# A change to a kernel

A Trainium2 kernel in raw Bass. Each change is traced through the code before it is run; then its result is given, and at the end why.

## The inputs

From the reference program:

~~~python
D_MODEL = 1024
BATCH = 1
SEQ = 256
DEPTH = 1
CTX_LEN = 256
GRID_W = 64
EPS = 1e-6
HG_HEADS = 4
HG_DK = 128
HG_DV = 128
HG_KDIM = HG_HEADS * HG_DK
HG_WIDTH = HG_HEADS * HG_DV
CHUNK = 32
HY_WIDTH = 512
HY_SHORT = 3
HY_EMB = 33
HY_FILTER_HIDDEN = 64
HY_FILTER_SCALE = 0.05
HY_DECAY_TARGET = 1e-2
HY_FAST_PCT = 0.3
HY_SLOW_PCT = 1.5
SPLIT_POINTS = (HG_KDIM, 2 * HG_KDIM, 3 * HG_KDIM, 3 * HG_KDIM + HG_WIDTH,
                3 * HG_KDIM + 2 * HG_WIDTH, 3 * HG_KDIM + 2 * HG_WIDTH + 3 * HY_WIDTH)
IN_WIDTH = 3 * HG_KDIM + 2 * HG_WIDTH + 3 * HY_WIDTH + 2 * D_MODEL
N_GROUPS = 4
EXPERTS_PER_GROUP = 8
TOP_K = 2
D_EXPERT = 512
F32 = jnp.float32
DEPTH_2 = 2
N_RET_HEADS = 4
RET_HEAD_DIM = 128
N_GLA_HEADS = 4
GLA_KEY_DIM = 64
GLA_VAL_DIM = 128
GLA_GATE_RANK = 16
GLA_GATE_NORM = 16.0
D_FF = 4 * D_MODEL
CHUNK_2 = 64
ROPE_BASE = 10000.0
LN2 = 0.6931471805599453
RET_W = N_RET_HEADS * RET_HEAD_DIM
GLA_K = N_GLA_HEADS * GLA_KEY_DIM
MIX_W = RET_W + GLA_V
def setup_inputs(seed=0):
    out = dict(first_inputs(seed))
    for name, value in second_inputs(seed + 1).items():
        if name != "x":
            out[name + "_2"] = value
    return out
def setup_inputs(seed=0):
    import zlib
    import numpy as np
    out = dict(_drawn_inputs(seed))
    spreads = {}
    factors = {'ctx': 8.0,
     'c_ctx': 8.0,
     'ada_b': 3.046,
     'norm1_g': 3.208,
     'hgrn_lb': 4.907,
     'hgrn_norm_g': 6.71,
     'hy_conv_b': 8.0,
     'hy_filt_b1': 3.816,
     'hy_filt_freq1': 5.273,
     'hy_filt_freq2': 6.138,
     'moe_router_g_b': 28.287,
     'moe_router_e_b': 24.729,
     'norm1_g_2': 4.085,
     'gla_gate_b_2': 3.722,
     'gla_norm_g_2': 8.0,
     'norm2_g_2': 4.344,
     'final_g_2': 2.712,
     'norm2_g': 2.979}
    for name, (base, spread) in spreads.items():
        noise = np.random.default_rng([zlib.crc32(name.encode()), seed]).standard_normal(out[name].shape)
        drawn = base * np.exp(spread * noise) if base else spread * noise
        out[name] = jnp.asarray(drawn.astype(out[name].dtype))
    for name, factor in factors.items():
        out[name] = (out[name] * factor).astype(out[name].dtype)
    return out
~~~

## The kernel

This version passes the check below. Parts that the changes do not touch are left out, as marked.

~~~python
from contextlib import ExitStack
import numpy as np
# ... lines 3 to 8 stand in the diff
AX = mybir.AxisListType
P = 128
D = 1024
KT = D // P
L = 256
# ... lines 14 to 21 left out
FT = FE // P
# ... lines 23 to 31 left out
RING = 4
# ... lines 33 to 112 left out
def build(nc, T, out):
    ctx = ExitStack()
    with ctx:
        def sb(name, shape, dt=F32):
            return ctx.enter_context(nc.sbuf_tensor(name, shape, dt))
        sems = {}
        def S(name):
# ... lines 120 to 128 stand in the diff
        silc = sb("silc", [P, 2, KT, 2])
        mod = sb("mod", [P, 3, 48, 2])
        gsc = sb("gsc", [P, 3, 2, KT, 2])
        RS = sb("RS", [P, 2 * L])
# ... lines 133 to 140 stand in the diff
        full = [ctx.enter_context(nc.semaphore(f"full{s}")) for s in range(RING)]
        used = S("ring_used")
        out_sem = S("out_stored")
        def vec(name, a=0, n=1):
            lo = VOFF[name][0] + a
            return vecs[:, lo:lo + n]
# ... lines 147 to 152 stand in the diff
        NMOE = 3 * NX
        L0 = MOE + NMOE
        MLP0 = L0 + 10
        L1 = MLP0 + 32
        MLP1 = L1 + 10
        END = MLP1 + 16
        WIN_ORDER = [1, 0, 3, 2, 4, 5, 6, 7, 8, 9, 10, 11]
        ADA_COLS = 384
        def cols(w, a, n):
            return w[:, bass.ds(a, n)].rearrange("(k p) n -> p k n", p=P)
# ... lines 163 to 173 stand in the diff
            def load(n, src, dst, loop=None):
                if loop is not None or n >= RING:
                    sp.wait_ge(used, (0 if loop is None else loop) + (n - RING + 1))
                sp.dma_start(dst, src).then_inc(full[n % RING], 16)
            for n in range(RING):
                load(n, cols(T["ada_w"], n * 512, 512), as_cols(n))
            with sp.Fori(1, 3) as i:
                for u in range(RING):
                    load(u, cols(T["ada_w"], (i * RING + u) * 512, 512), as_cols(u), i * RING)
            for j in range(12):
                n = WIN + 2 * j
                load(n, cols(T["w_in"], WIN_ORDER[j] * 512, 512), as_cols(n))
                load(n + 1, cols(T["ada_w_2"][0], j * 512, 512), as_cols(n + 1))
            load(MERGE, rows(T["w_proj_a"], 0, 512), as_rows(MERGE))
            load(MERGE + 1, rows(T["w_proj_b"], 0, 512), as_rows(MERGE + 1))
            for j in range(2):
                n = MERGE + 2 + j
                load(n, cols(T["w_out"], j * 512, 512), as_cols(n))
            with sp.Fori(0, NX // 4) as i:
                for u in range(4):
                    for m, (name, view) in enumerate((("moe_w_gate", as_cols), ("moe_w_up", as_cols), ("moe_w_down", as_rows))):
# ... lines 195 to 197 left out
            sp.wait_ge(S("passes_known"), 1)
            more = sp.value_load(npass[0:1, 0:1])
            with sp.If(more > 0):
                sp.wait_ge(used, MOE + NMOE)
                with sp.Fori(0, more) as q:
                    with sp.Fori(0, NX) as e:
                        for m, (name, view) in enumerate((("moe_w_gate", as_cols), ("moe_w_up", as_cols), ("moe_w_down", as_rows))):
                            sp.wait_ge(S("over_begun"), q * NX + e + 1)
                            sp.dma_start(view(m), T[name][e].rearrange("(k p) n -> p k n", p=P)).then_inc(S(f"over_w{m}"), 16)
                sp.wait_ge(S("experts_done"), 1)
            for l, first, mlp in ((0, L0, MLP0), (1, L1, MLP1)):
                for j in range(7):
                    load(first + j, cols(T["w_in_2"][l], j * 512, 512), as_cols(first + j))
                load(first + 7, cols(T["w_in_2"][l], 7 * 512, 2 * RANK), as_cols(first + 7, 2 * RANK))
                for j in range(2):
                    load(first + 8 + j, cols(T["w_out_2"][l], j * 512, 512), as_cols(first + 8 + j))
                with sp.Fori(0, 4) as i:
                    n = mlp
                    per = 8 if l == 0 else 4
                    for h in range(2):
                        load(n, cols(T["w_mlp1_2"][l], (i * 2 + h) * 512, 512), as_cols(n), i * per)
                        n += 1
                        if l == 0:
                            for a in range(2):
                                load(n, cols(T["ada_w_2"][1], (i * 4 + h * 2 + a) * ADA_COLS, ADA_COLS), as_cols(n, ADA_COLS), i * per)
                                n += 1
# ... lines 224 to 230 stand in the diff
        Vn = A3(1024, 4, 512)
        Gt = A3(3072, HG_H, L)
        K2 = [A3(4096 + 4096 * d, HG_H, 2 * L) for d in range(2)]
# ... lines 234 to 242 left out
        f_tab, f_dec = A(15360 + 2048, 1024), A3(15360 + 3072, 2, 512)
        f_z, f_w1, f_w2, f_w3 = A(19456, L), A(19712, 64), A(19776, 64), A(19840, 1024)
        f_h1, f_h2, f_t = A(20864, L), A(21120, L), A(21376, L)
        f_fw = A3(15360, 2, 512)
        f_inv0 = A(16384, 1024)
# ... lines 248 to 264 left out
        mtab = A(2400, P + CAP)
# ... lines 266 to 270 left out
        RT = A(3000, 1200)
# ... lines 272 to 275 left out
        HG = A(5200, 512)
        SIL = A3(5712, FT, CAP)
        HID = A3(5968, FT, CAP)
        YS = A(6224, D)
        SWT = A(7248, L)
# ... lines 281 to 284 left out
        DT = A(14336, 512)
        GUP = A3(14848, 2, L)
        b2t = A(15360, 3204)
# ... lines 288 to 292 left out
        gmask = A(18564, 256).bitcast(I32).rearrange("p (a b) -> p a b", a=2)
        lgam = A(18820, 24)
# ... lines 295 to 297 left out
        RVD = [A(RB + 1024 + 2048 * b, 512).rearrange("p (d k v) -> p d k v", d=2, k=2) for b in range(2)]
# ... lines 299 to 305 left out
        GST = A(20896, 768).rearrange("p (n t v) -> p n t v", n=3, t=2)
        GSC = A3(21664, 16, P)
        GT1, GT2 = A3(23712, 2, 512), A3(4096, 2, 512)
# ... lines 309 to 317 stand in the diff
        @block.tensor
        def _(pe):
            pend = [False]
            tiles = [0]
            def mm(o, l, r, start=True, stop=True, inc=None):
                ins = nc.tensor.matmul(o, l, r, start=start, stop=stop, skip_group_check=True)
                if inc is not None:
                    ins.then_inc(S(inc), 1)
                elif pend[0]:
# ... lines 327 to 332 stand in the diff
                    ins.then_inc(S(inc), 1)
            def flush():
                if pend[0]:
                    pe.drain().then_inc(used, 1)
                    pend[0] = False
            def chunk_in(n, turns=0):
                pe.wait_ge(full[n % RING], 16 * (n // RING + 1) + turns)
# ... lines 340 to 348 left out
            def stat(call, n=2 * L):
                for k in range(KT):
                    pe.wait_ge(S("squares"), 8 * call + k + 1)
                    mm(ps[6][:, 0:n], ones, H[:, k, 0:n], k == 0, k == KT - 1, "sum_ready" if k == KT - 1 else None)
            def ada(n, g, par, ncols=512, turns=0, blk=1):
                o = ps[6 + par]
                chunk_in(n, turns)
                pe.wait_ge(S("ada_out"), g + 1)
                for k in range(KT):
                    mm(o[0:2, 0:ncols], silc[:, blk, k, :], as_cols(n, ncols)[:, k, :], k == 0, k == KT - 1,
                       inc="ada_rows" if k == KT - 1 else None)
                chunk_used()
            def ada_turn(g, par, ncols=512):
                pe.wait_ge(S("ada_rows_out"), g + 1)
                m = ncols // P
                for t in range(m):
                    mm(ps[6 + par][:, 2 * t:2 * t + 2], mrow[par][:, t * P:(t + 1) * P], ident[0:2, 0:2],
                       inc="ada_turned" if t == m - 1 else None)
            def filters(d):
                for tb in range(2):
                    mm(ps[1 + tb], f_h2[0:64, tb * P:(tb + 1) * P], f_w3[0:64, d * 512:(d + 1) * 512], inc="filt_nat" if tb else None)
# ... lines 370 to 379 left out
            mm(ps[0][0:64, 0:L], f_w1[0:33, :], f_z[0:33, :], inc="filt_mm")
# ... lines 381 to 384 left out
            mm(ps[0][0:64, L:2 * L], f_w2[0:64, :], f_h1[0:64, :], inc="filt_mm")
# ... lines 386 to 388 left out
            filters(0)
# ... lines 390 to 393 left out
            filters(1)
            ada_turn(3, 1)
            with pe.Fori(1, 3) as i:
# ... lines 397 to 403 left out
            pe.drain().then_inc(S("spectrum"), 1)
            phase_end(pe, "filters")
            stat(0)
            pe.wait_ge(S("normed"), 16)
# ... lines 408 to 433 left out
            for d in range(2):
# ... lines 435 to 450 left out
                for tb in range(2):
                    for h in range(HG_H):
                        mm(ps[6 + tb][:, h * P:(h + 1) * P], KM[:, h, tb * P:(tb + 1) * P], QM[:, h, tb * P:(tb + 1) * P],
                           inc="scores" if h == 3 else None)
                pe.wait_ge(S("states_out"), 8 * d + 1)
                for bi in range(2):
# ... lines 457 to 459 left out
                    for j in range(4):
                        r = slice(32 * j, 32 * j + 32)
                        for h in range(HG_H):
                            mm(ps[j][:, h * P:(h + 1) * P], KEN[r, tb * 4 + h, :], Vn[r, tb, h * P:(h + 1) * P],
                               inc="updates" if (j, h) == (3, 3) else None)
# ... lines 465 to 515 left out
            for nt in range(KT):
                o = ps[nt % 4]
                if nt >= 4:
                    pe.wait_ge(S("merged"), nt - 3)
# ... lines 520 to 523 left out
            pe.drain().then_inc(used, 1)
            pe.drain().then_inc(used, 1)
            pe.wait_ge(S("merged"), 8)
# ... lines 527 to 541 left out
            pe.wait_ge(S("normed"), 16 + 8)
# ... lines 543 to 560 left out
            def gather(buf):
                for k in range(KT):
                    for tb in range(TB):
                        mm(ps[4][:, k * CAP:(k + 1) * CAP], HN[:, tb, k * P:(k + 1) * P], SGv[:, buf, tb, :], tb == 0, tb == 1,
                           inc="gathered" if (k, tb) == (7, 1) else None)
            pe.wait_ge(S("onehot"), 1)
            gather(0)
            with pe.Fori(0, NX // 4) as i:
                for u in range(4):
                    n = MOE + 3 * u
                    pe.wait_ge(S("gather_out"), i * 4 + u + 1)
                    for m in range(2):
                        chunk_in(n + m, i * 48)
                        for nt in range(FT):
                            for k in range(KT):
                                mm(ps[5][:, m * 256 + nt * CAP:m * 256 + (nt + 1) * CAP], as_cols(n + m)[:, k, nt * P:(nt + 1) * P],
                                   HG[:, k * CAP:(k + 1) * CAP], k == 0, k == KT - 1,
                                   inc="gate_up" if (nt, k, m) == (FT - 1, KT - 1, 1) else None)
# ... lines 579 to 586 left out
                    for nb in range(2):
                        for k in range(FT):
                            mm(ps[6 + nb][o, :], HID[:, k, :], as_rows(n + 2)[:, k, nb * 512:(nb + 1) * 512], k == 0, k == FT - 1,
                               inc="down" if (nb, k) == (1, FT - 1) else None)
                    chunk_used()
                    if u % 2:
# ... lines 593 to 598 left out
                        for k in range(KT):
                            mm(ps[k // 2][:, (k % 2) * L:(k % 2 + 1) * L], YS[:, k * P:(k + 1) * P], SWT, False, False,
                               inc="scattered" if k == 7 else None)
# ... lines 602 to 604 left out
            with pe.If(more > 0):
                pe.drain().then_inc(S("over_begun"), 1)
                with pe.Fori(0, more) as q:
                    with pe.Fori(0, NX) as e:
                        g = q * NX + e
                        pe.wait_ge(S("over_onehot"), g + 1)
                        for k in range(KT):
                            for tb in range(TB):
                                mm(ps[4][:, k * CAP:(k + 1) * CAP], HN[:, tb, k * P:(k + 1) * P], SGv[:, 0, tb, :], tb == 0, tb == 1,
                                   inc="over_gathered" if (k, tb) == (7, 1) else None)
                        pe.wait_ge(S("over_gather_out"), g + 1)
                        for m in range(2):
                            pe.wait_ge(S(f"over_w{m}"), g * 16 + 16)
                            for nt in range(FT):
                                for k in range(KT):
                                    mm(ps[5][:, m * 256 + nt * CAP:m * 256 + (nt + 1) * CAP], as_cols(m)[:, k, nt * P:(nt + 1) * P],
                                       HG[:, k * CAP:(k + 1) * CAP], k == 0, k == KT - 1,
                                       inc="over_gate_up" if (nt, k, m) == (FT - 1, KT - 1, 1) else None)
# ... lines 623 to 626 left out
                        for nb in range(2):
                            for k in range(FT):
                                mm(ps[6 + nb][0:CAP, :], HID[:, k, :], as_rows(2)[:, k, nb * 512:(nb + 1) * 512], k == 0, k == FT - 1,
                                   inc="over_down" if (nb, k) == (1, FT - 1) else None)
                        pe.wait_ge(S("over_out"), g + 1)
                        for k in range(KT):
                            mm(ps[k // 2][:, (k % 2) * L:(k % 2 + 1) * L], YS[0:CAP, k * P:(k + 1) * P], SWT[0:CAP, :], False, False,
                               inc="over_begun" if k == 7 else None)
            pe.drain().then_inc(S("experts_done"), 1)
# ... lines 636 to 639 left out
            for l, first, mlp in ((0, L0, MLP0), (1, L1, MLP1)):
                W = 2 * L if l == 0 else L
                stat(ncall)
                pe.wait_ge(S("normed"), (16 + 8 + 8, 16 + 8 + 8 + 32)[l] + 16)
# ... lines 644 to 669 left out
                for m, M in enumerate((RQ, RK)):
                    for h in range(RT_H):
                        mm(ps[4 + m * 2 + h // 2][:, (h % 2) * L:(h % 2 + 1) * L], PERM, M[:, h, 0:L],
                           inc="swapped" if h % 2 else None)
                phase_end(pe, f"l{l}_in")
                for h in range(RT_H):
# ... lines 676 to 690 left out
                    for side in sides:
# ... lines 692 to 694 left out
                        for sblk in range(2):
                            mm(o, RV[:, side * 2 + sblk, h * P:(h + 1) * P], RSC[side][:, sblk, :], sblk == 0, sblk == 1 and side == 1,
                               inc="r_head" if sblk and side else None)
# ... lines 698 to 702 left out
                for h in range(RT_H):
                    mm(ps[4 + h][:, 0:W], ones, OB[:, h, 0:W], inc="r_mean")
                pe.wait_ge(S("r_sq"), 4 * (l + 1))
                for h in range(RT_H):
                    mm(ps[h][:, 0:W], ones, OQ[:, h, 0:W], inc="r_var")
# ... lines 708 to 712 left out
                for d in range(2):
                    g = 2 * l + d
                    for t in range(2):
                        mm(ps[4 + t], GUP[0:32, d, t * P:(t + 1) * P], DT[0:32, :], inc="gate_mm")
# ... lines 717 to 722 left out
                    for ch in range(nx):
                        for h in range(4):
                            r = slice(64 * (h % 2), 64 * (h % 2) + 64)
                            k = ch * 2 + h // 2
                            mm(ps[6 + h % 2][:, (k % 4) * P:(k % 4 + 1) * P], GKM[r, h // 2, ch * P:(ch + 1) * P], GQM[r, h // 2, ch * P:(ch + 1) * P],
                               inc="g_scores" if h == 3 else None)
# ... lines 729 to 732 left out
                    for n, ch in enumerate(order[:3]):
                        for h in range(4):
                            r = slice(64 * (h % 2), 64 * (h % 2) + 64)
                            mm(ps[4 + n // 2][r, (n % 2) * L + (h // 2) * P:(n % 2) * L + (h // 2 + 1) * P],
                               GKN[:, ch, h * 64:(h + 1) * 64], GV[:, ch, h * P:(h + 1) * P], inc="g_update" if h == 3 else None)
# ... lines 738 to 741 left out
                    for n, ch in enumerate(order):
# ... lines 743 to 745 left out
                        for h in range(4):
                            r = slice(64 * (h % 2), 64 * (h % 2) + 64)
# ... lines 748 to 750 left out
                pe.drain().then_inc(S("g_done"), 1)
                pe.wait_ge(S("g_sq"), 4 * (l + 1))
                for h in range(4):
                    mm(ps[4 + h][:, 0:W], ones, OQ[:, h, 0:W], inc="g_sum")
                phase_end(pe, f"l{l}_gb")
                for j in range(2):
                    n = first + 8 + j
                    chunk_in(n)
                    for nt in range(4):
# ... lines 760 to 762 left out
                        for k in range(KT):
                            mm(ps[t % 4][:, 0:W], as_cols(n)[:, k, nt * P:(nt + 1) * P], YT[:, k, 0:W], k == 0, k == KT - 1,
                               "w_out_mm" if k == KT - 1 else None)
                    chunk_used()
                flush()
# ... lines 768 to 784 stand in the diff
                            for a in range(2):
# ... lines 786 to 798 stand in the diff
                            ada_turn(24 + i * 4 + u * 2 + 1, 1, ADA_COLS)
                    flush()
                if l == 1:
                    stat(ncall, L)
# ... lines 803 to 809 stand in the diff
            own = [0]
            tiles = [0]
            done = [0]
            def link(ins):
                own[0] += 1
                ins.then_inc(S("act_own"), 1)
                act.wait_ge(S("act_own"), own[0])
# ... lines 817 to 819 left out
            def norm(call):
                b, which, N, halves = CALLS[call]
                for k in range(KT):
                    A_(H[:, k, 0:N], X[:, k, 0:N], ACT.Square).then_inc(S("squares"), 1)
                act.wait_ge(S("sum_ready"), call + 1)
                rsqrt(RS[:, 0:N], ps[6][:, 0:N], D).then_inc(S("rms_ready"), 1)
                for k in range(KT):
                    if k % 4 == 0:
                        act.wait_ge(S("scaled"), 2 * call + k // 4 + 1)
                    for s in halves:
                        c = slice(s * L, (s + 1) * L)
                        if isinstance(b, str):
                            A_(X[:, k, c], H[:, k, c], ACT.Copy, scale=vec(b, k)).then_inc(S("normed"), 1)
                        else:
                            A_(H[:, k, c], H[:, k, c], ACT.Identity, scale=gsc[:, b, which, k, s:s + 1],
                               bias=mod[:, b, 24 * which + k, s:s + 1]).then_inc(S("normed"), 1)
# ... lines 836 to 841 left out
            def take(o, i, f=ACT.Copy, **kw):
                A_(o, i, f, **kw).then_inc(S("tile_free"), 1)
            def ada_rows(g, par, ncols=512):
                act.wait_ge(S("ada_rows"), g + 1)
                A_(mrow[par][:, 0:ncols], ps[6 + par][0:2, 0:ncols], ACT.Copy).then_inc(S("ada_rows_out"), 1)
# ... lines 847 to 855 left out
            with act.Fori(1, 3) as i:
                for u in range(RING):
                    ada_rows(i * RING + u, u % 2)
            act.wait_ge(S("spectrum"), 1)
            for ft in range(4):
                A_(KS[:, ft, :], ps[(3, 4, 5, 0)[ft]][:, :], ACT.Copy)
# ... lines 862 to 871 stand in the diff
                i.then_inc(S("lf_ready"), 1)
            def scan_exps(d):
                act.wait_ge(S("ctx_arg"), d + 1)
# ... lines 875 to 882 left out
                A_(et[:, 0:32].rearrange("p (h c) -> p h c", h=4), LX[d].rearrange("p h (c k) -> p h c k", k=HG_C)[:, :, :, end], ACT.Exp)\
# ... lines 884 to 906 left out
            phase_end(act, "projected")
            for d in range(2):
                if d == 1:
                    scan_exps(1)
                for j in range(4):
                    act.wait_ge(S("turned"), 4 * d + j + 1)
                    o = (KDN, KEN)[j // 2][:, (j % 2) * 4:(j % 2) * 4 + 4, :]
                    A_(o, ps[j][:, :].rearrange("p (a b) -> p a b", a=4), ACT.Copy).then_inc(S("turned_out"), 1)
                phase_end(act, "scan_f" if d == 0 else "scan_b")
            for b in range(2):
                v = ps[4 + b][:, :].rearrange("p (a b) -> p a b", a=2)
                A_(OS[:, 2 * b:2 * b + 2, :], v, ACT.Copy)
                i = A_(OSQ[:, 2 * b:2 * b + 2, :], v, ACT.Square)
# ... lines 920 to 929 left out
            for tb in range(2):
                act.wait_ge(S("un_turned"), tb + 1)
                A_(UN[:, tb, :], ps[4 + tb][:, :], ACT.Copy).then_inc(S("un_ready"), 1)
            phase_end(act, "hyena")
            phase_end(act, "merged")
            norm(1)
            for b in range(4):
                act.wait_ge(S("h_turned"), b + 1)
                A_(HN[:, b // 2, (b % 2) * 512:(b % 2 + 1) * 512], ps[b][:, :], ACT.Copy).then_inc(S("h_natural"), 1)
# ... lines 939 to 943 left out
            A_(HG, ps[4][:, :], ACT.Copy).then_inc(S("gather_out"), 1)
            with act.Fori(0, NX // 4) as i:
                for u in range(4):
# ... lines 947 to 949 left out
                    A_(HG, ps[4][:, :], ACT.Copy).then_inc(S("gather_out"), 1)
                    if u % 2:
                        act.wait_ge(S("down"), i * 4 + u + 1)
                        A_(YS[:, 0:512], ps[6][:, :], ACT.Copy)
                        A_(YS[:, 512:1024], ps[7][:, :], ACT.Copy).then_inc(S("pair_out"), 1)
            act.wait_ge(S("passes_known"), 1)
            more = act.value_load(npass[0:1, 0:1])
            with act.If(more > 0):
                with act.Fori(0, more) as q:
                    with act.Fori(0, NX) as e:
                        g = q * NX + e
                        act.wait_ge(S("over_gathered"), g + 1)
                        A_(HG, ps[4][:, :], ACT.Copy).then_inc(S("over_gather_out"), 1)
# ... lines 963 to 967 left out
                        A_(YS[0:CAP, 512:1024], ps[7][0:CAP, :], ACT.Copy).then_inc(S("over_out"), 1)
# ... lines 969 to 972 left out
            for l in range(LAYERS):
                W = 2 * L if l == 0 else L
                if l == 0:
                    act.wait_ge(S("normed"), done[0])
# ... lines 977 to 984 left out
                for j in range(8):
                    for nt in range(1 if j == 7 else 4):
# ... lines 987 to 1001 left out
                        elif j == 6:
                            take(YT[:, 4 + nt, 0:W], o[:, 0:W], ACT.Silu)
# ... lines 1004 to 1012 left out
                for h in range(RT_H):
# ... lines 1014 to 1018 left out
                    A_(RKN[b], ps[4][:, 0:2 * P].rearrange("p (a b) -> p a b", a=2), ACT.Copy).then_inc(S("rk_out"), 1)
                    act.wait_ge(S("r_state"), c + 1)
                    A_(RST[b], ps[5][:, 0:2 * P].rearrange("p (a b) -> p a b", a=2), ACT.Copy).then_inc(S("r_state_out"), 1)
                    act.wait_ge(S("r_head"), c + 1)
                    A_(OB[:, h, 0:W], ps[h][:, 0:W], ACT.Copy).then_inc(S("r_copied"), 1)
                for h in range(RT_H):
                    act.wait_ge(S("r_centred"), l * 4 + h + 1)
                    A_(OQ[:, h, 0:W], OB[:, h, 0:W], ACT.Square).then_inc(S("r_sq"), 1)
                for h in range(RT_H):
                    act.wait_ge(S("r_var"), l * 4 + h + 1)
                    rsqrt(OQ[:, h, 0:W], ps[h][:, 0:W], P).then_inc(S("r_inverse"), 1)
                phase_end(act, f"l{l}_ret")
                for d in range(2):
# ... lines 1032 to 1045 left out
                    A_(et[:, 32:40], GLg.rearrange("p t (c k) -> p (t c) k", k=P)[:, :, end], ACT.Exp, scale=1.0 / 16).then_inc(S("g_exp"), 1)
                    for b in range(2):
                        act.wait_ge(S("gk_turned"), 2 * g + b + 1)
                        A_(GKN[:, 2 * b:2 * b + 2, :], ps[4 + b][:, :].rearrange("p (a b) -> p a b", a=2), ACT.Copy).then_inc(S("gk_out"), 1)
# ... lines 1050 to 1052 left out
                for h in range(4):
                    A_(OB[:, h, 0:W], ps[h][:, 0:W], ACT.Copy)
                    A_(OQ[:, h, 0:W], ps[h][:, 0:W], ACT.Square).then_inc(S("g_sq"), 1)
                for h in range(4):
                    act.wait_ge(S("g_sum"), 4 * l + h + 1)
                    rsqrt(OQ[:, h, 0:W], ps[4 + h][:, 0:W], P).then_inc(S("g_inverse"), 1)
                phase_end(act, f"l{l}_gb")
                act.wait_ge(S("w_out_added"), 8 * (l + 1))
                norm(ncall)
                ncall += 1
# ... lines 1063 to 1074 stand in the diff
                if l == 1:
                    act.wait_ge(S("mlp_bank_free"), 66 * 2)
                    norm(ncall)
                phase_end(act, f"l{l}_mlp")
        @block.gpsimd
        def _(pool):
            G = nc.gpsimd
            def bring(dst, src, sem):
                pool.dma_start(dst, src).then_inc(S(sem), 16)
# ... lines 1084 to 1086 left out
            bring(A(15360, 4096), T["hy"], "filter_in")
# ... lines 1088 to 1091 left out
            bring(X[:, :, 0:L], tall(T["x"]), "x_in")
            bring(X[:, :, L:2 * L], tall(T["ctx"]), "x_in")
            bring(A3(0, KT, L), tall(T["pos"]), "x_in")
            bring(hmask[:, :, :], T["hg_mask"].rearrange("p (a b) -> p a b", a=2), "x_in")
            for name in ("filters", "projected", "scan_f", "scan_b"):
                phase_end(pool, name)
                if name == "projected":
                    bring(X[:, :, L:2 * L], tall(T["ctx_2"]), "ctx2_in")
            bring(A(15360, 2048), T["hy"][:, 0:2048], "hy_in")
            phase_end(pool, "hyena")
            phase_end(pool, "merged")
            bring(mtab, T["moe"], "moe_in")
            bring(WR, tall(T["wr"]), "moe_in")
            bring(b2t, T["b2"], "b2_in")
            bring(gmask, T["b2_mask"].rearrange("p (a b) -> p a b", a=2), "b2_in")
# ... lines 1107 to 1114 stand in the diff
            own = [0]
            def link(ins):
                own[0] += 1
                ins.then_inc(S("dve_own"), 1)
                dve.wait_ge(S("dve_own"), own[0])
            def bc(ap, shape):
                return ap.broadcast_to(shape)
# ... lines 1122 to 1132 left out
            def norm(call):
                N = CALLS[call][2]
                dve.wait_ge(S("rms_ready"), call + 1)
                for a in range(2):
                    V.tensor_tensor(H[:, 4 * a:4 * a + 4, 0:N], X[:, 4 * a:4 * a + 4, 0:N],
# ... lines 1138 to 1141 left out
            link(V.tensor_tensor(lbc[:, 0:8], vec("lb", 0, 8), vec("lb", 8, 8), ALU.max))
            V.tensor_tensor(lbc[:, 8:16], vec("lb", 0, 8), lbc[:, 0:8], ALU.subtract)
            V.tensor_tensor(lbc[:, 16:24], vec("lb", 8, 8), lbc[:, 0:8], ALU.subtract).then_inc(S("lb_arg"), 1)
            for k in range(2):
                dve.drain().then_inc(S("ada_out"), 1)
            TWO_PI, ROUND = 2 * np.pi, 12582912.0
            HI = 6.28125
            for i in range(2):
# ... lines 1150 to 1156 left out
                link(V.tensor_scalar(k, k, ROUND, None, ALU.subtract))
# ... lines 1158 to 1166 left out
                take_chunk(0, 2 + d, d, 8 + 4 * d)
            with dve.Fori(1, 3) as i:
                for u in range(RING):
# ... lines 1170 to 1185 stand in the diff
                for h in range(HG_H):
                    V.tensor_scalar(K2[d][:, h, :], K2[d][:, h, :], lbc[:, 32 + 4 * d + h:33 + 4 * d + h], None, ALU.mult)
                one = bc(ones[:, 0:1], [P, L])
# ... lines 1189 to 1197 left out
                V.tensor_tensor(KM, KM, LC[d], ALU.subtract).then_inc(S("ctx_arg"), 1)
                v = lambda a: a.rearrange("p h (c k) -> p h c k", k=HG_C)
                mid, end = (16, 31) if d == 0 else (15, 0)
                for h in range(HG_H):
# ... lines 1202 to 1204 left out
                    V.tensor_tensor(QM[:, h, :].rearrange("p (c k) -> p c k", k=HG_C), B, m, ALU.subtract)
                    i = V.tensor_tensor(QD[:, h, :].rearrange("p (c k) -> p c k", k=HG_C), e, B, ALU.subtract)
# ... lines 1207 to 1210 left out
                dve.drain().then_inc(S("hg_arg"), 1)
# ... lines 1212 to 1224 left out
            phase_end(dve, "projected")
            for d in range(2):
# ... lines 1227 to 1235 left out
                for n in range(7):
# ... lines 1237 to 1242 left out
                    e = et[:, 0:32].rearrange("p (h c) -> p h c", h=4)[:, :, ch:ch + 1]
                    link(V.tensor_tensor(o, s, bc(e, [P, 4, P]), ALU.mult))
                    V.tensor_tensor(o, o, ps[ch % 4][:, :].rearrange("p (h v) -> p h v", h=4), ALU.add).then_inc(S("states_out"), 1)
                phase_end(dve, "scan_f" if d == 0 else "scan_b")
# ... lines 1247 to 1276 left out
            for nt in range(KT):
# ... lines 1278 to 1281 left out
                V.tensor_tensor(MIX[:, nt, :], MIX[:, nt, :], MT[:, nt, :], ALU.add).then_inc(S("merged"), 1)
# ... lines 1283 to 1294 left out
            def r3(off, n):
                return RT[:, off:off + 2 * n].rearrange("p (a b) -> p a b", a=2)
            def onehot_of_max(x, n, mx, cum, oh):
                link(V.tensor_reduce(mx, x, AX.X, ALU.max))
# ... lines 1299 to 1306 left out
            V.tensor_tensor(r3(16, 4), gl_, bc(gm, [P, TB, NG]), ALU.subtract).then_inc(S("rt_arg"), 1)
# ... lines 1308 to 1313 left out
            for b in range(TB):
                i = V.tensor_reduce(el[:, b, :], prod[:, b].rearrange("p g e -> p e g"), AX.X, ALU.add)
# ... lines 1316 to 1322 left out
            V.tensor_tensor(ex, m2, m1, ALU.subtract).then_inc(S("rt_arg"), 1)
            dve.wait_ge(S("rt_exp"), 2)
            zs, one_e, w1, w2 = r3(240, 1), r3(242, 1), r3(244, 1), r3(246, 1)
            V.tensor_reduce(zs, r3(16, 4), AX.X, ALU.add)
# ... lines 1327 to 1345 left out
            link(V.tensor_reduce(cnt, ps[5][0:1, 2 * NX:3 * NX], AX.X, ALU.max))
            for k in range(3):
                i = V.tensor_scalar(over[:, k:k + 1], cnt, float(CAP * (k + 1)), None, ALU.is_gt)
            link(i)
            link(V.tensor_reduce(RT[0:1, 304:305], over, AX.X, ALU.add))
            V.tensor_copy(npass[0:1, 0:1], RT[0:1, 304:305]).then_inc(S("passes_known"), 1)
# ... lines 1352 to 1358 stand in the diff
                if also:
                    i.then_inc(S(also), 1)
            dve.wait_ge(S("cleared"), 1)
            onehots(0, 0, 0, 0, "onehot")
            with dve.Fori(0, NX // 4) as i:
                for u in range(4):
                    v = u + 1
                    onehots(i * 4 + v, v % 2, (v // 2) % 2, v % 2, "onehot", "pair_weights" if v % 2 else None)
# ... lines 1367 to 1373 left out
            with dve.If(more > 0):
                with dve.Fori(0, more) as q:
                    dve.wait_ge(S("over_begun"), q * NX + 1)
                    V.tensor_scalar(RKM, RKM, -float(CAP), None, ALU.add).then_inc(S("over_ranked"), 1)
                    with dve.Fori(0, NX) as e:
# ... lines 1379 to 1385 stand in the diff
                        V.tensor_copy(SWT[0:CAP, :], ps[4][0:CAP, 0:L]).then_inc(S("over_weights"), 1)
            dve.wait_ge(S("experts_done"), 1)
            for k in range(KT):
                i = V.scalar_tensor_tensor(X[:, k, 0:L], ps[k // 2][:, (k % 2) * L:(k % 2 + 1) * L], mod[:, 0, 40 + k, 0:1], X[:, k, 0:L],
# ... lines 1390 to 1393 left out
            phase_end(dve, "experts")
            ncall = 3
            for l in range(LAYERS):
                W = 2 * L if l == 0 else L
# ... lines 1398 to 1440 left out
                for h in range(RT_H):
                    dve.wait_ge(S("r_mean"), l * 4 + h + 1)
                    V.scalar_tensor_tensor(OB[:, h, 0:W], ps[4 + h][:, 0:W], -1.0 / P, OB[:, h, 0:W], ALU.mult, ALU.add).then_inc(S("r_centred"), 1)
                for h in range(RT_H):
                    dve.wait_ge(S("r_inverse"), l * 4 + h + 1)
                    link(V.tensor_tensor(OB[:, h, 0:W], OB[:, h, 0:W], OQ[:, h, 0:W], ALU.mult))
                    V.tensor_tensor(YT[:, h, 0:W], YT[:, h, 0:W], OB[:, h, 0:W], ALU.mult)
                phase_end(dve, f"l{l}_ret")
                nx = 4 if l == 0 else 2
                for d in range(2):
# ... lines 1451 to 1455 left out
                    link(V.scalar_tensor_tensor(GLg, GT1, 0.0, GT2, ALU.min, ALU.subtract))
# ... lines 1457 to 1464 left out
                    V.tensor_tensor(v(GT1), v(GLg), bc(v(GLg)[:, :, mid:mid + 1], [P, 8, P]), ALU.subtract)
                    V.tensor_tensor(v(GT2), bc(v(GLg)[:, :, end:end + 1], [P, 8, P]), v(GLg), ALU.subtract).then_inc(S("g_arg"), 1)
# ... lines 1467 to 1470 left out
                    V.tensor_tensor(GQM[:, :, 0:W], GQM[:, :, 0:W], GQ[:, :, 0:W], ALU.mult).then_inc(S("gqm_ready"), 1)
                    dve.wait_ge(S("g_exp"), 3 * g + 3)
                    link(V.tensor_tensor(GQD[:, :, 0:W], GQD[:, :, 0:W], GQ[:, :, 0:W], ALU.mult))
# ... lines 1474 to 1480 left out
                    for n in range(3):
# ... lines 1482 to 1487 left out
                        e = et[:, 32:40].rearrange("p (t c) -> p t c", t=2)[:, :, order[n]:order[n] + 1]
# ... lines 1489 to 1492 left out
                for h in range(4):
                    dve.wait_ge(S("g_inverse"), 4 * l + h + 1)
                    link(V.tensor_tensor(OB[:, h, 0:W], OB[:, h, 0:W], OQ[:, h, 0:W], ALU.mult))
                    V.scalar_tensor_tensor(YT[:, 4 + h, 0:W], OB[:, h, 0:W], vec("gla_g", l), YT[:, 4 + h, 0:W], ALU.mult, ALU.mult)
                phase_end(dve, f"l{l}_gb")
                def add(t, o, gate):
                    for s in range(W // L):
                        i = V.scalar_tensor_tensor(X[:, t, s * L:(s + 1) * L], o[:, s * L:(s + 1) * L], mod[:, 1 + l, gate + t, s:s + 1],
                                                   X[:, t, s * L:(s + 1) * L], ALU.mult, ALU.add)
                    return i
                for t in range(KT):
                    dve.wait_ge(S("w_out_mm"), 8 * l + t + 1)
                    add(t, ps[t % 4], 16).then_inc(S("w_out_added"), 1)
                norm(ncall)
# ... lines 1507 to 1515 stand in the diff
                        for t in range(KT):
                            dve.wait_ge(S("mlp_mm"), 64 * l + (i * 2 + u) * 8 + t + 1)
                            add(t, ps[4 + t % 2], 40).then_inc(S("mlp_bank_free"), 1)
                        if l == 0:
                            take_chunk(2, 24 + c + 1, 1, (c + 1) * 3, ADA_COLS)
                if l == 0:
                    dve.wait_ge(S("ada_out"), 2 + 40)
                    gains(2)
# ... lines 1524 to 1530 stand in the diff
    import concourse.bacc as _bacc
    from concourse.bass_utils import run_bass_kernel_spmd as _run
    I = {k: np.asarray(v) for k, v in inputs.items()}
# ... lines 1534 to 1539 left out
    for name in ("moe_w_gate", "moe_w_up", "moe_w_down"):
        a = I[name]
        arrays[name] = a.reshape(NX, *a.shape[3:])
# ... lines 1543 to 1556 left out
    parts = {
# ... lines 1558 to 1566 left out
        "eps": np.full((P, 1), EPS, np.float32), "one": np.ones((P, 1), np.float32),
# ... lines 1568 to 1572 left out
    for name, a in arrays.items():
        feed["in_" + name] = a
        T[name] = nc.dram_tensor("in_" + name, a.shape, mybir.dt.from_np(a.dtype), kind="ExternalInput").ap()
# ... lines 1576 to 1579 left out
~~~

## The check

Each version is built for the chip and then run in the instruction-level simulator with its race detector on. The run must end, and the outputs must be finite and agree with the reference within bounds. A version can fail by a data race, a semaphore race, a deadlock, NaN or inf, wrong values, a read of memory that it has not written, or a refusal by the build. The simulator fills memory that was never written with NaN and refuses most reads of bytes that still belong to an earlier tile.

## Change 1, to the kernel above

~~~diff
--- before.py
+++ after.py
@@ -3,6 +3,7 @@
 import concourse.bass as bass
 from concourse import mybir
 F32 = mybir.dt.float32
+F32R = mybir.dt.float32r
 I32 = mybir.dt.int32
 ALU = mybir.AluOpType
 ACT = mybir.ActivationFunctionType
@@ -120,9 +121,7 @@
             if name not in sems:
                 sems[name] = ctx.enter_context(nc.semaphore(name))
             return sems[name]
-        ring = sb("ring", [P, RING, KT * 512])
         X = sb("X", [P, KT, 2 * L])
-        H = sb("H", [P, KT, 2 * L])
         base = sb("base", [P, 2 * P + 2 * L])
         hmask = sb("hmask", [P, 2, P], I32)
         vecs = sb("vecs", [P, NVEC])
@@ -133,8 +132,17 @@
         lbc = sb("lbc", [P, 40])
         npass = sb("npass", [1, 8], I32)
         mrow = [sb("mod_rows", [2, 512])[:, :], RS[0:2, :]]
+        et = sb("chunk_decay", [P, 64])
         AR = 25600
-        ar = sb("arena", [P, AR])
+        with ExitStack() as once:
+            def shared(name, shape, dt=F32):
+                return once.enter_context(nc.sbuf_tensor(name, shape, dt))
+            ring = [shared(f"ring{s}", [P, KT * 512]) for s in range(RING)]
+            H = shared("H", [P, KT, 2 * L])
+            ar = shared("arena", [P, AR])
+        ring_r = [sb(f"ring_low{s}", [P, KT * 512], F32R) for s in range(RING)]
+        Hl = sb("H_low", [P, KT, 2 * L], F32R)
+        ar_r = sb("arena_r", [P, AR], F32R)
         ps = [ctx.enter_context(nc.psum_tensor(f"bank{b}", [P, 512], F32))[:, :] for b in range(8)]
         ident, ones = base[:, 0:P], base[:, P:2 * P]
         r32 = [base[:, 2 * P:2 * P + L], base[:, 2 * P + L:2 * P + 2 * L]]
@@ -147,6 +155,8 @@
         def A(off, n):
             assert off + n <= AR, (off, n)
             return ar[:, off:off + n]
+        def AR3(off, a, b):
+            return ar_r[:, off:off + a * b].rearrange("p (a b) -> p a b", a=a)
         def A3(off, a, b):
             return A(off, a * b).rearrange("p (a b) -> p a b", a=a)
         ADA1, WIN, MERGE, MOE = 0, 12, 36, 40
@@ -163,11 +173,15 @@
         def rows(w, a, n):
             return w[bass.ds(a, n), :].rearrange("(k p) n -> p k n", p=P)
         def slot(n):
-            return ring[:, n % RING, :]
-        def as_cols(n, w=512):
+            return ring[n % RING][:, :]
+        def low(n):
+            return ring_r[n % RING][:, :]
+        def as_cols(n, w=512, slot=slot):
             return slot(n)[:, 0:KT * w].rearrange("p (k n) -> p k n", k=KT)
-        def as_rows(n):
+        def as_rows(n, slot=slot):
             return slot(n).rearrange("p (k n) -> p k n", k=4)
+        PHASES = ["filters", "projected", "scan_f", "scan_b", "hyena", "merged", "experts",
+                  "l0_in", "l0_ret", "l0_gf", "l0_gb", "l0_out", "l0_mlp", "l1_in", "l1_ret", "l1_gf", "l1_gb", "l1_out", "l1_mlp"]
         block = ctx.enter_context(nc.Block())
         @block.sync
         def _(sp):
@@ -224,7 +238,7 @@
                         src = T["w_mlp2_2"][l].rearrange("(j k p) n -> j p k n", p=P, k=4)[i * 2 + h]
                         load(n, src, as_rows(n), i * per)
                         n += 1
-            sp.wait_ge(S("result_ready"), 1)
+            sp.wait_ge(S("phase"), 4 * len(PHASES))
             sp.dma_start(out.rearrange("(k p) n -> p k n", p=P), X[:, :, 0:L]).then_inc(out_sem, 16)
             sp.wait_ge(out_sem, 16)
         Qt = A3(0, HG_H, L)
@@ -309,9 +323,14 @@
         OB = A3(0, 4, 512)
         OQ = A3(2048, 4, 512)
         HA = A3(0, 4, 512)
-        bars = {"n": 0}
-        PHASES = ["filters", "projected", "scan_f", "scan_b", "hyena", "merged", "experts",
-                  "l0_in", "l0_ret", "l0_gf", "l0_gb", "l0_out", "l0_mlp", "l1_in", "l1_ret", "l1_gf", "l1_gb", "l1_out", "l1_mlp"]
+        HAl = AR3(0, 4, 512)
+        HAh = AR3(2048, 4, 512)
+        Hh = AR3(18848, KT, 512)
+        W1h, W2h = ar_r[:, 4096:8192], ar_r[:, 8192:12288]
+        W1h_cols, W2h_rows = W1h.rearrange("p (k n) -> p k n", k=KT), W2h.rearrange("p (k n) -> p k n", k=4)
+        def mlp_chunks(l, u, m, i):
+            per = (4, 2)[l]
+            return (MLP0, MLP1)[l] + per * u + (per - 1) * m, i * (32 if l == 0 else 16), i * 2 * per, per
         def phase_end(eng, name):
             eng.drain().then_inc(S("phase"), 1)
             eng.wait_ge(S("phase"), 4 * (PHASES.index(name) + 1))
@@ -327,6 +346,10 @@
                     ins.then_inc(used, 1)
                     pend[0] = False
                 return ins
+            def mm3(o, w, x, start, stop, inc=None):
+                mm(o, w[0], x[0], start, False)
+                mm(o, w[0], x[1], False, False)
+                mm(o, w[1], x[0], False, stop, inc)
             def tr(o, i, inc=None):
                 ins = nc.tensor.transpose(o, i, ident)
                 if inc is not None:
@@ -768,17 +791,18 @@
                 stat(ncall, W)
                 ncall += 1
                 phase_end(pe, f"l{l}_out")
-                pe.wait_ge(S("normed"), (16 + 8 + 8 + 16 + 16, 16 + 8 + 8 + 32 + 16 + 8)[l])
+                pe.wait_ge(S("h_split"), l + 1)
                 with pe.Fori(0, 4) as i:
                     n = mlp
                     turns = i * (32 if l == 0 else 16)
                     for u in range(2):
                         j = i * 2 + u
-                        chunk_in(n, turns)
+                        pe.wait_ge(S("w1_split"), 8 * l + j + 1)
                         for nt in range(4):
+                            c = slice(nt * P, (nt + 1) * P)
                             for k in range(KT):
-                                mm(ps[nt][:, 0:W], as_cols(n)[:, k, nt * P:(nt + 1) * P], H[:, k, 0:W], k == 0, k == KT - 1,
-                                   "hid_mm" if k == KT - 1 else None)
+                                mm3(ps[nt][:, 0:W], (W1h_cols[:, k, c], as_cols(n, slot=low)[:, k, c]), (Hh[:, k, 0:W], Hl[:, k, 0:W]),
+                                    k == 0, k == KT - 1, "hid_mm" if k == KT - 1 else None)
                         chunk_used()
                         n += 1
                         if l == 0:
@@ -786,13 +810,14 @@
                                 ada(n, 24 + i * 4 + u * 2 + a, a, ADA_COLS, turns)
                                 n += 1
                             ada_turn(24 + i * 4 + u * 2, 0, ADA_COLS)
-                        chunk_in(n, turns)
+                        pe.wait_ge(S("w2_split"), 8 * l + j + 1)
                         pe.wait_ge(S("hid_out"), 32 * l + j * 4 + 4)
                         for nt in range(KT):
                             pe.wait_ge(S("mlp_bank_free"), (64 + 2) * l + j * 8 + nt + 1)
+                            c = slice(nt * P, (nt + 1) * P)
                             for k in range(4):
-                                mm(ps[4 + nt % 2][:, 0:W], as_rows(n)[:, k, nt * P:(nt + 1) * P], HA[:, k, 0:W], k == 0, k == 3,
-                                   "mlp_mm" if k == 3 else None)
+                                mm3(ps[4 + nt % 2][:, 0:W], (W2h_rows[:, k, c], as_rows(n, slot=low)[:, k, c]), (HAh[:, k, 0:W], HAl[:, k, 0:W]),
+                                    k == 0, k == 3, "mlp_mm" if k == 3 else None)
                         chunk_used()
                         n += 1
                         if l == 0:
@@ -803,7 +828,6 @@
                 phase_end(pe, f"l{l}_mlp")
         CALLS = [(0, 0, 2 * L, (0, 1)), (0, 1, L, (0,)), ("fin", 0, L, (0,)), (1, 0, 2 * L, (0, 1)), (1, 1, 2 * L, (0, 1)),
                  (2, 0, 2 * L, (0, 1)), (2, 1, L, (0,)), ("fin2", 0, L, (0,))]
-        et = sb("chunk_decay", [P, 64])
         @block.scalar
         def _(act):
             A_ = nc.scalar.activation
@@ -862,10 +886,8 @@
             act.wait_ge(S("lb_arg"), 1)
             A_(lbc[:, 8:24], lbc[:, 8:24], ACT.Exp).then_inc(S("lb_exp"), 1)
             phase_end(act, "filters")
-            act.wait_ge(S("x_ready"), 1)
             norm(0)
             def gate_log(d):
-                act.wait_ge(S("lb_ready"), 1)
                 for h in range(HG_H):
                     i = A_(L2[d][:, h, :], L2[d][:, h, :], ACT.Ln, scale=lbc[:, 32 + 4 * d + h:33 + 4 * d + h],
                            bias=lbc[:, 24 + 4 * d + h:25 + 4 * d + h])
@@ -1063,12 +1085,21 @@
                 phase_end(act, f"l{l}_out")
                 with act.Fori(0, 4) as i:
                     for u in range(2):
+                        n, turns, chunks, back = mlp_chunks(l, u, 0, i)
+                        act.wait_ge(full[n % RING], 16 * (n // RING + 1) + turns)
+                        act.wait_ge(used, n - back + 1 + chunks)
+                        A_(W1h, slot(n), ACT.Copy).then_inc(S("w1_high"), 1)
+                        n, turns, chunks, back = mlp_chunks(l, u, 1, i)
+                        act.wait_ge(full[n % RING], 16 * (n // RING + 1) + turns)
+                        act.wait_ge(used, n - back + 1 + chunks)
+                        A_(W2h, slot(n), ACT.Copy).then_inc(S("w2_high"), 1)
                         for nt in range(4):
                             n = 32 * l + (i * 2 + u) * 4 + nt + 1
                             act.wait_ge(S("hid_mm"), n)
                             A_(HA[:, nt, 0:W], ps[nt][:, 0:W], ACT.Relu).then_inc(S("hid_relu"), 1)
                             act.wait_ge(S("hid_relu"), n)
-                            A_(HA[:, nt, 0:W], HA[:, nt, 0:W], ACT.Square).then_inc(S("hid_out"), 1)
+                            A_(HAh[:, nt, 0:W], HA[:, nt, 0:W], ACT.Square)
+                            A_(HA[:, nt, 0:W], HA[:, nt, 0:W], ACT.Square).then_inc(S("hid_square"), 1)
                         if l == 0:
                             for a in range(2):
                                 ada_rows(24 + i * 4 + u * 2 + a, a, ADA_COLS)
@@ -1107,8 +1138,21 @@
             for l in range(LAYERS):
                 bring(GUP[0:32, :, :], T["gup"][l].rearrange("d r n -> r d n"), "b2_in")
                 phase_end(pool, "experts" if l == 0 else "l0_mlp")
-                for name in ("in", "ret", "gf", "gb", "out") + (("mlp",) if l else ()):
+                W = 2 * L if l == 0 else L
+                for name in ("in", "ret", "gf", "gb", "out"):
                     phase_end(pool, f"l{l}_{name}")
+                with pool.Fori(0, 4) as i:
+                    for u in range(2):
+                        j = i * 2 + u
+                        pool.wait_ge(S("w1_high"), 8 * l + j + 1)
+                        n = mlp_chunks(l, u, 0, i)[0]
+                        G.tensor_tensor(low(n), slot(n), A(4096, 4096), ALU.subtract).then_inc(S("w1_split"), 1)
+                        for nt in range(4):
+                            pool.wait_ge(S("hid_square"), 32 * l + j * 4 + nt + 1)
+                            G.tensor_tensor(HAl[:, nt, 0:W], HA[:, nt, 0:W], A3(2048, 4, 512)[:, nt, 0:W], ALU.subtract)\
+                                .then_inc(S("hid_out"), 1)
+                if l:
+                    phase_end(pool, "l1_mlp")
         @block.vector
         def _(dve):
             V = nc.vector
@@ -1170,16 +1214,15 @@
                     take_chunk(0, i * RING + u, u % 2, (i * RING + u) * 4)
             dve.wait_ge(S("x_in"), 16 * 4)
             dve.wait_ge(S("base_in"), 16)
-            V.tensor_tensor(X[:, :, 0:L], X[:, :, 0:L], A3(0, KT, L), ALU.add).then_inc(S("x_pos"), 1)
+            V.tensor_tensor(X[:, :, 0:L], X[:, :, 0:L], A3(0, KT, L), ALU.add)
             dve.wait_ge(S("lb_exp"), 1)
             link(V.tensor_tensor(lbc[:, 0:8], lbc[:, 8:16], lbc[:, 16:24], ALU.add))
             link(V.reciprocal(lbc[:, 0:8], lbc[:, 0:8]))
             link(V.tensor_tensor(lbc[:, 24:32], lbc[:, 8:16], lbc[:, 0:8], ALU.mult))
-            V.tensor_scalar(lbc[:, 32:40], lbc[:, 24:32], -1.0, 1.0, ALU.mult, ALU.add).then_inc(S("lb_ready"), 1)
+            V.tensor_scalar(lbc[:, 32:40], lbc[:, 24:32], -1.0, 1.0, ALU.mult, ALU.add)
             dve.wait_ge(S("ada_out"), 14)
             gains(0)
             phase_end(dve, "filters")
-            dve.drain().then_inc(S("x_ready"), 1)
             norm(0)
             def scan_prep(d):
                 dve.wait_ge(S("lf_ready"), d + 1)
@@ -1352,7 +1395,8 @@
             def onehots(e, buf, pair, half, sem, also=None):
                 for tb in range(TB):
                     i = V.tensor_scalar(SGv[:, buf, tb, :], IOTA, RKM[:, tb, bass.ds(e, 1)], None, ALU.is_equal)
-                i.then_inc(S(sem), 1)
+                if sem:
+                    i.then_inc(S(sem), 1)
                 for tb in range(TB):
                     i = V.tensor_scalar(SWv[:, pair, tb, half * CAP:(half + 1) * CAP], IOTA, RKM[:, tb, bass.ds(e, 1)],
                                         CMB[:, tb, bass.ds(e, 1)], ALU.is_equal, ALU.mult)
@@ -1379,7 +1423,7 @@
                         g = q * NX + e
                         dve.wait_ge(S("over_ranked"), q + 1)
                         dve.wait_ge(S("over_begun"), g + 1)
-                        onehots(e, 0, 0, 0, "over_sg", "over_onehot")
+                        onehots(e, 0, 0, 0, None, "over_onehot")
                         dve.wait_ge(S("over_silu"), g + 1)
                         V.tensor_tensor(HID, SIL, ps[5][:, 256:512].rearrange("p (a b) -> p a b", a=FT), ALU.mult).then_inc(S("over_hidden"), 1)
                         dve.wait_ge(S("over_turned"), g + 1)
@@ -1507,9 +1551,17 @@
                 ncall += 1
                 for k in range(2):
                     dve.drain().then_inc(S("mlp_bank_free"), 1)
+                for k in range(KT):
+                    dve.wait_ge(S("normed"), 48 + 2 * k + 2 if l == 0 else 80 + k + 1)
+                    link(V.tensor_copy(Hh[:, k, 0:W], H[:, k, 0:W]))
+                    i = V.tensor_tensor(Hl[:, k, 0:W], H[:, k, 0:W], A3(18848, KT, 512)[:, k, 0:W], ALU.subtract)
+                i.then_inc(S("h_split"), 1)
                 phase_end(dve, f"l{l}_out")
                 with dve.Fori(0, 4) as i:
                     for u in range(2):
+                        dve.wait_ge(S("w2_high"), 8 * l + i * 2 + u + 1)
+                        n = mlp_chunks(l, u, 1, i)[0]
+                        V.tensor_tensor(low(n), slot(n), A(8192, 4096), ALU.subtract).then_inc(S("w2_split"), 1)
                         if l == 0:
                             c = i * 4 + u * 2
                             take_chunk(2, 24 + c, 0, c * 3, ADA_COLS)
@@ -1524,7 +1576,6 @@
                 else:
                     norm(ncall)
                     dve.wait_ge(S("normed"), 96)
-                    dve.drain().then_inc(S("result_ready"), 1)
                 phase_end(dve, f"l{l}_mlp")
 _OUTS = [((1, L, D), "float32")]
 def kernel(**inputs):
~~~

### Trace

1. The hunks in order.
 - The F32R dtype is added.
 - `ring` becomes four tensors. `ring`, `H` and the arena are entered in an inner `ExitStack`, closed, and followed by `ring_low{s}`, `H_low` and `arena_r` as F32R. `et` moves up. `AR3`, `low(n)` and a `slot=` argument appear, and `PHASES` moves.
 - SP waits `phase` 4*len(PHASES) in place of `result_ready`.
 - New views are HAl (0..2047), HAh (2048..4095), W1h (4096..8191), W2h (8192..12287) and Hh (18848..22943), plus `mlp_chunks`.
 - PE gains `mm3`; its MLP waits become `h_split`, `w1_split`, `w2_split`.
 - ACT loses the `x_ready` and `lb_ready` waits and writes the high parts. Its squares signal `hid_square`.
 - Pool writes W1 low and HAl, and signals `hid_out`.
 - DVE writes Hh, Hl and W2 low, and drops `x_pos`, `lb_ready`, `x_ready`, `over_sg` and `result_ready`.

2. Do the two sets of names cover the same bytes? The first set is 4 rings of 16384 bytes, H of 8*512*4 = 16384, and an arena of 102400. The second set has the same order and sizes and begins after the first is released in reverse. Nothing else is allocated between, so each pair coincides. The footprint does not grow. If they did not coincide, H_low would still be written by DVE and ring_low by Pool or DVE, but the arena high reads would need the alias: `A(4096, 4096)` reads what ACT wrote as W1h. Equal order and size gives it.

3. Removed waits. `x_ready` and `lb_ready` followed DVE writes that precede `phase_end(dve, "filters")`, which drains. ACT passes `phase_end(act, "filters")` at `phase` 4 before `norm(0)` and `gate_log`. Both are covered. No printed line waits on `x_pos` or `over_sg`. `over_onehot` is attached to the later instruction of `onehots`, behind the SG writes on the strict FIFO DVE.

4. Final store. PHASES has 7 + 12 = 19 names, so SP waits 76. The value comes only when PE, ACT, Pool and DVE have each drained after `l1_mlp`. Pool does arrive: `l0_mlp` at the top of its l=1 trip, `l1_mlp` under `if l`. The final X writes are ACT's, before its drain. Closed.

5. Chunk numbers. Layer 0 loads w1, ada, ada, w2 per half, so w1 is MLP0+4u and w2 MLP0+4u+3; `per*u + (per-1)*m` with per=4 gives these. Layer 1 gives 2u+m. One i trip is 8 or 4 chunks, thus 32 or 16 on each `full`, matching `turns`. The slot index ignores i, and 8 and 4 are multiples of RING.

6. Can ACT overwrite W1h or W2h while PE reads? It waits `used >= n - back + 1 + chunks`. At l=0, i=0, u=1, w1: MLP0+4-4+1 = MLP0+1, the release of chunk MLP0, the previous w1. At i=1, u=0, w2: MLP0+3-3+8 = MLP0+8, the release of MLP0+7. At l=1, i=3, u=1, w2: MLP1+3-1+12 = MLP1+14, the release of chunk MLP1+13, the previous w2. The release rides a later matmul, and the Trainium skill's TensorE page says matmuls complete in program order. Pool and DVE readers come before PE through the split semaphores. Ordered.

7. Can that wait deadlock? In layer 1 the release of the previous w2 pends until PE's next matmul without inc, the first of the next w1. That needs `w1_split`, from `w1_high`, which ACT issues before its w2 wait. The w1 chunk's own release rides the first w2 `mm3` product, after `w2_split` and `hid_out`; ACT asks for it only at its next w1. In layer 0, the w2 release rides `ada_turn`'s first product, which needs `ada_rows_out` from the ACT trip already ended; `flush()` closes each i trip. SP's load of MLP0+7 asks `used >= MLP0+4`, given by that same product. No cycle.

8. Ring slots are rewritten in place. ACT reads after `full`, Pool or DVE subtracts after `w1_high` or `w2_high`, and PE reads after the split. SP refills only after `used`. Each step hands on the earlier order.

9. Hidden tiles. Relu to HA, wait `hid_relu`, Square to HAh, then Square in place with `hid_square`. The HAh write has no increment, but a strict FIFO ACT has it ahead of the signalled one. The second Square overwrites in place what the first also reads, with no wait between the two. Pool's count 32l+4j+nt+1 matches eight trips of four, last 64. Pool writes HAl over HA. Could the next Relu meet Pool's read? Relu of j+1 waits `hid_mm`, which PE reaches only past `hid_out` 32l+4j+4. The same wait protects ps[0..3] and the PE reads of HAh and HAl.

10. The H split. Layer 0: `normed` stands at 48 and two halves per k give 50 to 64. Layer 1: 80 with one half gives 81 to 88. The formulae agree. The copy is linked before the subtract reads it, and only the last subtract signals `h_split`, ahead of which the FIFO holds the rest. PE's `stat` read of H is earlier, as `normed` follows `sum_ready`. The last ACT norm squares into H after `mlp_bank_free` 132, past every Hl read.

11. Arena regions. gmask ends at 18820 and lgam at 18844, under 18848; b2t is 15360..18563; GUP and DT sit above 12288. GST and GSC overlap Hh, but their work ends before `l0_gb`, and layer 1 rebuilds them. HAh over OQ and W1h over GT2 fall after `l_out`. Other tables in left-out lines cannot be checked.

12. Operands. Every F32R matmul operand is written under an F32R name by ACT, DVE or Pool, both sides of each product are F32R, and widths are 512 or 256. Pool touches only SBUF. `mm3` starts only on its first product at k=0, one open group per bank. Dropping only low*low keeps the accuracy near fp32. Pool's ops stay within each core's own partitions.

13. Weighing: nothing traced leads to failure. The riskiest new access is ACT's rewrite of W2h, closed by `act.wait_ge(used, n - back + 1 + chunks)`. Left over are the hidden arena tables and the builder's treatment of aliased names. The forecast is that it passes.

Verdict before the run: it passes the check (chance of passing: 82 in 100).

### Result

The version read memory that it had not written, or went out of bounds.

~~~text
RuntimeError: Attempt to read data for sbuf tensor arena (id: 23) accessed memory that's potentially conflicting with
  - arena_r (line 118, 
~~~

## Trying a fix

The message, cut after `arena_r (line 118, `, names a read through `arena` of bytes that conflict with `arena_r`. Change 1 gives one address range both names. DVE writes `Hh` through `arena_r` and then reads it as `A3(18848, KT, 512)`, which is `arena`; this is likely the refused read, since it is the first such pair in the code's order. The same addresses do not make the same owner. The slip recurs in three places: `A(4096, 4096)` for `W1h`, `A(8192, 4096)` for `W2h`, and `A3(2048, 4, 512)` for `HAh`. Each subtraction must read the high part through the tensor that wrote it. Reading `arena_r` with `bitcast(F32)` supplies that. Moving the writes to `arena` would instead make the matmul operands cross names. `H`, `HA` and `slot(n)` are read under their writers' names.

~~~diff
--- before.py
+++ after.py
@@ -1147,8 +1147,8 @@
                         pool.wait_ge(S("w1_high"), 8 * l + j + 1)
                         n = mlp_chunks(l, u, 0, i)[0]
-                        G.tensor_tensor(low(n), slot(n), A(4096, 4096), ALU.subtract).then_inc(S("w1_split"), 1)
+                        G.tensor_tensor(low(n), slot(n), W1h.bitcast(F32), ALU.subtract).then_inc(S("w1_split"), 1)
                         for nt in range(4):
                             pool.wait_ge(S("hid_square"), 32 * l + j * 4 + nt + 1)
-                            G.tensor_tensor(HAl[:, nt, 0:W], HA[:, nt, 0:W], A3(2048, 4, 512)[:, nt, 0:W], ALU.subtract)\
+                            G.tensor_tensor(HAl[:, nt, 0:W], HA[:, nt, 0:W], HAh[:, nt, 0:W].bitcast(F32), ALU.subtract)\
                                 .then_inc(S("hid_out"), 1)
                 if l:
@@ -1555,5 +1555,5 @@
                     dve.wait_ge(S("normed"), 48 + 2 * k + 2 if l == 0 else 80 + k + 1)
                     link(V.tensor_copy(Hh[:, k, 0:W], H[:, k, 0:W]))
-                    i = V.tensor_tensor(Hl[:, k, 0:W], H[:, k, 0:W], A3(18848, KT, 512)[:, k, 0:W], ALU.subtract)
+                    i = V.tensor_tensor(Hl[:, k, 0:W], H[:, k, 0:W], Hh[:, k, 0:W].bitcast(F32), ALU.subtract)
                 i.then_inc(S("h_split"), 1)
                 phase_end(dve, f"l{l}_out")
@@ -1562,5 +1562,5 @@
                         dve.wait_ge(S("w2_high"), 8 * l + i * 2 + u + 1)
                         n = mlp_chunks(l, u, 1, i)[0]
-                        V.tensor_tensor(low(n), slot(n), A(8192, 4096), ALU.subtract).then_inc(S("w2_split"), 1)
+                        V.tensor_tensor(low(n), slot(n), W2h.bitcast(F32), ALU.subtract).then_inc(S("w2_split"), 1)
                         if l == 0:
                             c = i * 4 + u * 2
~~~

All four high parts are now read under the name that wrote them, with unchanged addresses, sizes and waits, so the ownership conflict should go. The kernel already uses `bitcast` on an arena slice for `gmask`. The risks left are a left-out arena table lying under a high or low part and read later as `arena`, and a second fault in the MLP loops that this early stop hid. The traced counts and releases speak against the second. Chance of passing: 80 in 100.

The patched version passed the check.

The run confirms that reading the four high parts through `arena_r` clears the refusal, and that nothing behind it fails the check; the patched version was not run on a chip. Addresses, values and waits stay the same, so the program does what it did and the check is quiet. Nothing is given up. The four edits ran together, so none is proven alone, and the first refused read stays likely.

## Why change 1 failed

The rule that decides the case comes from the check's text: the simulator refuses most reads of bytes that still belong to an earlier tile. The message shows it treating two tensor names over one range that way. Before the change the arena had one name, so no read could meet a second owner. By the code a chip would read the intended bytes, since `link`, `w1_high`, `hid_square` and `w2_high` already order writer before reader; only the checker objects.

The trace in hindsight. Step 2 went wrong. It noted that "`A(4096, 4096)` reads what ACT wrote as W1h" and closed with "Equal order and size gives it." That proves equal addresses and assumes that equal addresses are enough, although the check also refuses most reads of bytes that still belong to an earlier tile.

Step 12 tested only one direction: operands under F32R names. It never asked under which name the four F32 subtrahends had been written. Step 10 stood on the exact pair, "The copy is linked before the subtract reads it", and settled only its order. Step 13 listed "the builder's treatment of aliased names" as left over, although the question was the simulator's and the stated check bore on it.

The recounted numbers of steps 4 to 6 agree with the code: 76 for the store, 8 and 4 chunks per trip, and `used >= MLP1+14` at the last w2. The patched version passed with every wait unchanged.

To carry over. When a change gives one memory range two tensor names, list the last writer's name for every read. Equal addresses and a correct wait do not satisfy this simulator; a view of the writer's own tensor does, with a bitcast where the dtype differs.
